# A change to a kernel

A Trainium2 kernel in raw Bass. Each change is traced through the code before it is run; then its result is given, and at the end why.

## The inputs

From the reference program:

~~~python
D_MODEL = 2048
BATCH = 1
SEQ = 256
DEPTH = 1
MIX_WIDTH = D_MODEL
ATTN_WIDTH = MIX_WIDTH // 2
LRU_WIDTH = MIX_WIDTH - ATTN_WIDTH
HEAD_DIM = 64
N_Q_HEADS = ATTN_WIDTH // HEAD_DIM
N_KV_HEADS = 4
Q_PER_KV = N_Q_HEADS // N_KV_HEADS
WINDOW = 128
BLOCK = 128
ROPE_THETA = 10000.0
LRU_BLOCK = 64
N_LRU_BLOCKS = LRU_WIDTH // LRU_BLOCK
CONV_WIDTH = 4
CONV_PAD_LEFT = 2
CONV_PAD_RIGHT = CONV_WIDTH - 1 - CONV_PAD_LEFT
LRU_C = 8.0
PEER_HEADS = 8
PEER_QDIM = 256
PEER_HALF = PEER_QDIM // 2
N_KEYS = 128
N_EXPERTS = N_KEYS * N_KEYS
PEER_TOPK = 16
PEER_CHUNK = 128
EPS = 1e-6
NEG = -1e30
Q_COLS = N_Q_HEADS * HEAD_DIM
KV_COLS = N_KV_HEADS * HEAD_DIM
IN_COLS = Q_COLS + 2 * KV_COLS + 2 * LRU_WIDTH
DEPTH_2 = 2
N_A_LAYERS = DEPTH_2 // 2
N_B_LAYERS = DEPTH_2 - N_A_LAYERS
SSD_EXPAND = 2
SSD_D_INNER = SSD_EXPAND * D_MODEL
SSD_HEAD_DIM = 64
SSD_N_HEADS = SSD_D_INNER // SSD_HEAD_DIM
SSD_N_GROUPS = 8
SSD_HEADS_PER_GROUP = SSD_N_HEADS // SSD_N_GROUPS
def setup_inputs(seed=0):
    out = dict(first_inputs(seed))
    for name, value in second_inputs(seed + 1).items():
        if name != "x":
            out[name + "_2"] = value
    return out
def setup_inputs(seed=0):
    import zlib
    import numpy as np
    out = dict(_drawn_inputs(seed))
    spreads = {}
    factors = {'sink': 8.0,
     'fwd_ba': 8.0,
     'fwd_bx': 8.0,
     'bwd_ba': 8.0,
     'bwd_bx': 8.0,
     'g_attn_out': 4.927,
     'g_lru_out': 5.356,
     'g_ffn': 8.0,
     'ada_b_2': 6.647,
     'ln_g_2': 3.938,
     'ln_b_2': 4.016,
     'a_conv_b_2': 8.0,
     'a_D_2': 8.0,
     'a_norm_g_2': 8.0}
    for name, (base, spread) in spreads.items():
        noise = np.random.default_rng([zlib.crc32(name.encode()), seed]).standard_normal(out[name].shape)
        drawn = base * np.exp(spread * noise) if base else spread * noise
        out[name] = __import__('jax').numpy.asarray(drawn.astype(out[name].dtype))
    for name, factor in factors.items():
        out[name] = (out[name] * factor).astype(out[name].dtype)
    return out
~~~

## The kernel

This version passes the check below. Parts that the changes do not touch are left out, as marked.

~~~python
from contextlib import ExitStack
import numpy as np
import concourse.bass as bass
from concourse import mybir
ALU = mybir.AluOpType
ACT = mybir.ActivationFunctionType
AX = mybir.AxisListType
F32 = mybir.dt.float32
F32R = mybir.dt.float32r
BF16 = mybir.dt.bfloat16
U32 = mybir.dt.uint32
ds = bass.ds
P = 128
S = 256
TT = S // P
D = 2048
KC = D // P
TILE = 1024
# ... lines 19 to 22 left out
QC = NQ * HD
KVC = 2 * NKV * HD
LRU = 1024
LC = LRU // P
# ... lines 27 to 46 left out
PC = Columns()
# ... lines 48 to 55 left out
CC = Columns()
# ... lines 57 to 64 left out
STREAM = [
# ... lines 66 to 70 left out
FIRST_BODY = {}
BODIES = 0
for _name, _n in STREAM:
    FIRST_BODY[_name] = BODIES
    BODIES += _n
NB = dict(STREAM)
# ... lines 77 to 90 left out
        self.eng, self.sem, self.n = eng, sem, 0
# ... lines 92 to 98 left out
    def wait(self, back=0):
# ... lines 100 to 111 left out
def build(nc, a, out):
    ctx = ExitStack()
    with ctx:
# ... lines 115 to 119 left out
        def sem(name):
            if name not in names:
                names[name] = ctx.enter_context(nc.semaphore(name))
            return names[name]
        PS = psum("PS", [P, 8, 512])
        X = sb("X", [P, TT, D])
# ... lines 126 to 137 left out
        xt_hi, xt_lo = xt[:, :, 0, :], xt[:, :, 1, :]
        raw = sb("raw", [P, 4, TILE])
        w_hi = sb("w_hi", [P, 4, TILE], F32R)
        w_lo = sb("w_lo", [P, 4, TILE], F32R)
# ... lines 142 to 146 left out
        pc = sb("pc", [P, PC.n])
        gain = sb("gain", [P, KC])
        diag = sb("diag", [P, TT, P])
        xtmp = sb("xtmp", [P, 2, S])
        second_half = xtmp
        stat = sb("stat", [P, 16])
        silu_c = sb("silu_c", [P, KC])
        mod = sb("mod", [P, 96])
        ident = cc[:, CC["ident"]:CC["ident"] + P]
        ones = cc[:, CC["ones"]:CC["ones"] + P]
        mixer = ExitStack()
        rr = sb("rr", [P, 2, LC, S], F32, mixer)
        convT = sb("convT", [P, LC, S], F32, mixer)
        gateT = sb("gateT", [P, LC, S], F32, mixer)
# ... lines 161 to 163 left out
        sm = sb("sm", [P, 8, 3, 4], F32, mixer)
# ... lines 165 to 174 left out
        wbd = sb("wbd", [P, 4, LC, P], F32, gating)
        gating.close()
        qn = sb("qn", [P, TT, QC], F32, mixer)
        kvn = sb("kvn", [P, TT, KVC], F32, mixer)
# ... lines 179 to 221 left out
        row = sb("row", [P, D], F32, final)
# ... lines 223 to 283 left out
        last = ExitStack()
# ... lines 285 to 293 left out
        after_q.close()
# ... lines 295 to 305 stand in the diff
        z_bank = (7, 4)
        SCORES_AT = (3, 5, 7, 9, 10, 12, 13, 14)
        TURN_AT = tuple(s + 2 for s in SCORES_AT)
# ... lines 309 to 314 stand in the diff
        POOL_BODIES = 12
        GATE_UNITS = [(kind, pair) for kind in (0, 2, 1, 3) for pair in range(LC // 2)]
# ... lines 317 to 340 left out
        def rotate_keys(eng, link, tt):
            rotate(eng, link, tt, kvn[:, tt, 0:NKV * HD], NKV, [kdup[:, tt, :, r, :] for r in range(2)])
        def tile_source(name, j, u, half=0):
            if name[:-1] == "up":
                return a["u_emb"][4 * j + (2 * EB * int(name[-1]) + u)]
            if name[:-1] == "down":
                return a["v_emb"][8 * j + (2 * (EB * int(name[-1]) + u - EB * half) + half)]
# ... lines 348 to 357 stand in the diff
                    sp.wait_ge(lo_done, 4 * (j + FIRST_BODY[name]) + u - 3)
                sp.dma_start(raw[:, u, :], tile_source(name, j, u, half)).then_inc(raw_loaded[u], 16)
            for name, n in STREAM:
# ... lines 361 to 366 left out
                if name == "xbc":
# ... lines 368 to 370 left out
                    sp.wait_ge(sem("decay_done"), 1)
                    sp.dma_start(decay_kept, dts[:, 1, :]).then_inc(sem("decay_stored"), 16)
                    with sp.Fori(10, n) as j:
                        for u in range(4):
                            weight(name, j, u)
                    continue
                start = 0
# ... lines 378 to 383 stand in the diff
                        weight(name, j, u)
            for n, (tt, columns) in enumerate(((0, slice(0, TILE)), (0, slice(TILE, D)), (1, slice(0, TILE)),
                                               (1, slice(TILE, TILE + 512)), (1, slice(TILE + 512, D)))):
                sp.wait_ge(sem("out_ready"), n + 1)
                sp.dma_start(out[:, tt, columns], X[:, tt, columns]).then_inc(sem("stored"), 16)
# ... lines 389 to 396 stand in the diff
            for kind in range(4):
                for half in range(2):
                    pool.dma_start(wbd[64 * half:64 * half + 64, kind, :, 64 * half:64 * half + 64],
                                   a["gate_w"][kind, half]).then_inc(sem("bd_loaded"), 16)
            def low(body, u):
                pool.wait_ge(hi_done, 4 * body + u + 1)
                pool.tensor_tensor(w_lo[:, u, :], raw[:, u, :], w_hi[:, u, :].bitcast(F32), ALU.subtract)\
                    .then_inc(lo_done, 1)
            def lows(name, start=0, end=None):
                if start == 0:
                    pool.wait_ge(lo_done, 4 * (FIRST_BODY[name] + 1))
# ... lines 408 to 473 left out
        def _(pe):
            def three(o, w_h, w_l, x_h, x_l, start, stop):
                pe.matmul(o, w_h, x_h, start=start, stop=False, skip_group_check=True)
                pe.matmul(o, w_h, x_l, start=False, stop=False, skip_group_check=True)
                return pe.matmul(o, w_l, x_h, start=False, stop=stop, skip_group_check=True)
            def spare_products(n, bank, x=xt_hi[:, KC - 1, :]):
                for _ in range(n):
                    pe.matmul(PS[:, bank, 0:S], x[:, 0:P], x, start=True, stop=True,
                              skip_group_check=True)
# ... lines 483 to 489 left out
            def wide_block(name, j, b):
                for h in range(2):
                    u = 2 * b + h
                    pe.wait_ge(lo_done, 4 * j + (4 * FIRST_BODY[name] + u + 1))
# ... lines 494 to 497 left out
            def block_product(name, j, b, o, source=(xt_hi, xt_lo)):
                for h in range(2):
                    u = 2 * b + h
                    pe.wait_ge(lo_done, 4 * j + (4 * FIRST_BODY[name] + u + 1))
                    for k in range(8):
                        w = slice(k * P, k * P + P)
                        last = three(o, w_hi[:, u, w], w_lo[:, u, w],
                                     source[0][:, 8 * h + k, :], source[1][:, 8 * h + k, :],
                                     h == 0 and k == 0, h == 1 and k == 7)
                    last.then_inc(tile_used, 1)
            def channel_blocks(name, free, before):
                with pe.Fori(0, NB[name]) as j:
# ... lines 510 to 531 stand in the diff
                    if c % 4 == 0:
                        pe.wait_ge(sem("rows_scaled"), 4 * n + c // 4 - 3)
                        pe.wait_ge(sem("rows_scaled_too"), 4 * n + c // 4 - 3)
                    if c >= 6:
                        pe.wait_ge(xt_lo_done, KC * n + c - 5)
                    for tt in range(TT):
                        last = pe.transpose(turned_at(name, c)[:, tt * P:tt * P + P], rows[:, tt, c * P:c * P + P], ident)
                    last.then_inc(xt_turned, 1)
                def chunk_products(c):
                    h = c // 8
                    if c % 8 == 0:
                        pe.wait_ge(lo_done, 4 * FIRST_BODY[name] + h + 3)
                    pe.wait_ge(xt_lo_done, KC * n + c + 1)
# ... lines 545 to 580 left out
            def token_columns(tiles, body0, bank0, kpt, after=None, source=(xt_hi, xt_lo)):
                n = 16 // kpt
                for i in range(n):
                    pe.wait_ge(lo_done, tiles + (body0 * 4 + i + 1))
                    for kk in range(kpt):
                        k = i * kpt + kk
                        for tt in range(TT):
                            for g in range(2 // kpt):
# ... lines 589 to 592 left out
                                pe.matmul(o, source[0][:, k, t], w_hi[:, u, c:c + 512], start=k == 0, stop=False)
                                pe.matmul(o, source[1][:, k, t], w_hi[:, u, c:c + 512], start=False, stop=False)
                                last = pe.matmul(o, source[0][:, k, t], w_lo[:, u, c:c + 512],
                                                 start=False, stop=k == KC - 1)
# ... lines 597 to 620 stand in the diff
                pe.wait_ge(dve_free, 2 + DVE_BLOCKS["rec"] + 2 * pair + 2)
                if n >= 2:
                    pe.wait_ge(sem("unit_read"), n - 1)
                for c in range(2):
                    last = pe.matmul(PS[:, 6 + n % 2, c * S:c * S + S], wbd[:, kind, 2 * pair + c, :],
# ... lines 626 to 634 left out
            def gate_half(s):
                b, h = divmod(s, 2)
# ... lines 637 to 643 stand in the diff
                    last = three(PS[:, 2 + b % 2, 0:S], w_hi[:, s % 4, w], w_lo[:, s % 4, w],
                                 xt_hi[:, 8 * h + k, :], xt_lo[:, 8 * h + k, :], h == 0 and k == 0, h == 1 and k == 7)
                last.then_inc(tile_used, 1)
            def turn_heads():
                pe.wait_ge(sem("q_out"), 2)
# ... lines 649 to 690 left out
            for s in range(16):
# ... lines 692 to 694 left out
                if s in VALUES_AT:
                    values(VALUES_AT.index(s))
                if s in TURN_AT:
# ... lines 698 to 704 stand in the diff
            spare_products(8, 7)
            values(7)
# ... lines 707 to 712 left out
            def out_tile(t, rows=range(TT)):
                half, m = t // 16, t % 16
                pe.wait_ge(lo_done, 4 * FIRST_BODY["w_out"] + t + 1)
                if half == 0:
                    pe.wait_ge(sem("y_low"), m + 1)
                for tt in rows:
                    for g in range(2):
                        o = PS[:, 4 * half + 2 * tt + g, :]
                        t_, c = slice(tt * P, tt * P + P), slice(g * 512, g * 512 + 512)
                        pe.matmul(o, y_hi[:, m, t_], w_hi[:, t % 4, c], start=m == 0, stop=False,
                                  skip_group_check=True)
                        pe.matmul(o, y_lo[:, m, t_], w_hi[:, t % 4, c], start=False, stop=False,
                                  skip_group_check=True)
                        last = pe.matmul(o, y_hi[:, m, t_], w_lo[:, t % 4, c], start=False, stop=m == 15,
                                         skip_group_check=True)
                return last
            spare_products(22, 7)
            pe.wait_ge(sem("rstd_done"), 2)
            for c in range(LC):
                for tt in range(TT):
                    last = pe.matmul(PS[:, 4 + c // 2, (c % 2) * S + tt * P:(c % 2) * S + tt * P + P],
# ... lines 734 to 740 stand in the diff
                    pe.wait_ge(sem("lru_root"), 1)
                out_tile(t).then_inc(tile_used, 1)
# ... lines 743 to 752 left out
            pe.wait_ge(act_free, 2 + ACT_BLOCKS["w_pq"])
            wide_blocks("w_pq", sem("halves_added"), WIDE["w_pq"])
            pe.wait_ge(sem("keys_loaded"), 16)
            def score_keys(tt):
                if tt == 0:
                    pe.wait_ge(sem("halves_added"), 2 + WIDE["w_pq"] + 16)
# ... lines 759 to 818 left out
            def down_tile(name, j, u, half, start=False, stop=False, last_block=None, rows=(1, 0)):
                pe.wait_ge(lo_done, 4 * (j + FIRST_BODY[name]) + u + 1)
                pe.wait_ge(stage_lo_done, 4 * j + (CHUNKS[name] + u + 1))
                for tt in rows:
                    if tt == 0 and last_block:
                        pe.wait_ge(act_free, last_block)
                    for g in range(2):
                        o = PS[:, 4 * half + 2 * tt + g, :]
                        t, c = slice(tt * P, tt * P + P), slice(g * 512, g * 512 + 512)
                        pe.matmul(o, st(st_hi, st2_hi, u)[:, t], w_hi[:, u, c], start=start, stop=False,
                                  skip_group_check=True)
                        pe.matmul(o, st(st_lo, st2_lo, u)[:, t], w_hi[:, u, c], start=False, stop=False,
                                  skip_group_check=True)
                        last = pe.matmul(o, st(st_hi, st2_hi, u)[:, t], w_lo[:, u, c], start=False, stop=stop,
                                         skip_group_check=True)
# ... lines 834 to 1020 left out
            wide_blocks("k2", sem("halves_added"), WIDE["k2"])
# ... lines 1022 to 1069 left out
            def head_values(h):
# ... lines 1071 to 1076 left out
                for g in range(DG):
                    for kt in range(2):
                        last = pe.matmul(PS[:, 7, P:2 * P], pT2[:, 3 + 2 * g + kt, :],
                                         v2n[:, kt, h * P + g * 1024:h * P + g * 1024 + P],
                                         start=g == 0 and kt == 0, stop=g == DG - 1 and kt == 1,
                                         skip_group_check=True)
# ... lines 1083 to 1101 left out
            def out_tile(i, rows=range(TT)):
# ... lines 1103 to 1105 left out
                for k in range(2):
                    chunk = 2 * pair + k
                    for tt in rows:
                        o, t, c = PS[:, 2 * part + tt, :], slice(tt * P, tt * P + P), slice(k * 512, k * 512 + 512)
                        pe.matmul(o, o_hi[:, chunk, t], w_hi[:, i % 4, c], start=chunk == 0, stop=False,
                                  skip_group_check=True)
                        pe.matmul(o, o_lo[:, chunk, t], w_hi[:, i % 4, c], start=False, stop=False,
                                  skip_group_check=True)
                        last = pe.matmul(o, o_hi[:, chunk, t], w_lo[:, i % 4, c], start=False, stop=chunk == DH - 1,
                                         skip_group_check=True)
# ... lines 1116 to 1132 left out
        def _(act):
            def high(body, u, first=False):
                act.wait_ge(raw_loaded[u], 16 * (body + 1))
                if not first:
                    act.wait_ge(tile_used, 4 * body + u - 3)
                act.activation(w_hi[:, u, :], raw[:, u, :], ACT.Copy).then_inc(hi_done, 1)
# ... lines 1139 to 1141 left out
            def wide_bodies(name):
                for b in range(2):
                    act.wait_ge(tile_used, 4 * FIRST_BODY[name] + 2 * b + 2)
                    half_out(name, b, b, PAIR_BANKS[name][b]).then_inc(sem("half_out"), 1)
                    act.sem_inc(act_free, 1)
                    high(FIRST_BODY[name] + 1, b + 1)
                high(FIRST_BODY[name] + 1, 3)
                with act.Fori(1, NB[name]) as j:
                    for u in range(4):
                        if u % 2 == 1:
                            act.wait_ge(tile_used, 4 * (j + FIRST_BODY[name]) + u + 1)
                            half_out(name, 2 * j + u // 2, u // 2).then_inc(sem("half_out"), 1)
                            act.sem_inc(act_free, 1)
                        high(j + FIRST_BODY[name] + 1, u)
            def bodies(name, evac=None, start=0, n=None, last=False):
                n = NB[name] if n is None else n
                with act.Fori(start, start + n) as j:
                    for u in range(4):
                        if not last:
                            high(j + FIRST_BODY[name] + 1, u)
# ... lines 1162 to 1173 stand in the diff
                    act.activation(rows[:, 0, columns], X[:, 0, columns], ACT.Copy, scale=stat[:, 12:13])\
                        .then_inc(sem("rows_scaled"), 1)
            def high_ahead(name, c):
                if c == 14:
                    high(FIRST_BODY[name] + 1, 0)
            def balanced(name, scale, bias, ahead):
                n = TURNS[name]
                for c in range(KC):
                    ahead(c)
                    act.wait_ge(xt_turned, KC * n + c + 1)
                    if c % 2:
                        if c > 1:
                            act.wait_ge(xt_lo_done, KC * n + c - 1)
                        act.activation(xtmp[:, 1, :], turned_at(name, c), ACT.Identity, scale=scale[:, c:c + 1],
                                       bias=bias[:, c:c + 1]).then_inc(sem("xt_full"), 1)
                    act.activation(xt_hi[:, c, :], turned_at(name, c), ACT.Identity, scale=scale[:, c:c + 1],
                                   bias=bias[:, c:c + 1]).then_inc(xt_hi_done, 1)
            def root(o, i, scale, eps):
                return act.activation(o, i, ACT.Sqrt, scale=scale, bias=pc[:, PC[eps]:PC[eps] + 1])
# ... lines 1193 to 1215 stand in the diff
                for c in range(2):
                    x, i = PS[:, 6 + n % 2, c * S:c * S + S], 2 * pair + c
                    b = kind * LC + i
                    if kind % 2 == 0:
                        last = act.activation(rr[:, kind // 2, i, :], x, ACT.Sigmoid,
# ... lines 1221 to 1224 left out
            def decays(step):
# ... lines 1226 to 1228 left out
                if step % (2 * LC) < LC:
                    act.activation(aa[:, dr, c, :], rr[:, dr, c, :], ACT.Exp,
                                   scale=spl[:, 7, dr * LC + c:dr * LC + c + 1]).then_inc(sem("decay_taken"), 1)
                else:
                    if c == 0:
                        act.wait_ge(sem("decay_taken"), LC * (dr + 1))
                    last = act.activation(rr[:, dr, c, :], rr[:, dr, c, :], ACT.Tanh,
                                          scale=spl[:, 6, dr * LC + c:dr * LC + c + 1])
# ... lines 1237 to 1245 left out
                    for step in range(4 * i - 32, 4 * i - 28):
                        decays(step)
# ... lines 1248 to 1255 stand in the diff
                if i in (3, 6):
                    dr = i // 6
                    act.wait_ge(sem("one_minus_done"), dr + 1)
# ... lines 1259 to 1277 stand in the diff
                last.then_inc(sem("probs_done"), 1)
            def turned_probs(n):
# ... lines 1280 to 1282 left out
                act.activation(pT[:, :, :].rearrange("p c s -> p (c s)"), PS[:, 4:6, :].rearrange("p b n -> p (b n)"),
                               ACT.Copy).then_inc(sem("pT_done"), 1)
# ... lines 1285 to 1289 left out
            for s in range(16):
                gate_half(s)
                if s == 2:
# ... lines 1293 to 1295 left out
                    act.activation(kT[:, :, :].rearrange("p c s -> p (c s)"),
                                   PS[:, 0:2, :].rearrange("p b n -> p (b n)"), ACT.Copy).then_inc(sem("qkT_done"), 1)
                    act.wait_ge(sem("window_loaded"), 32)
                    act.wait_ge(sem("qkT_done"), 2)
                    act.activation(PS[:, 7, 0:NQ], sinkb[:, :], ACT.Copy).then_inc(sem("sinks_out"), 1)
# ... lines 1301 to 1311 left out
            root(stat[:, 2:4], stat[:, 0:2], 1.0 / QC, "eps").then_inc(sem("rms_root"), 1)
            for c in range(LC):
# ... lines 1314 to 1320 stand in the diff
                act.wait_ge(sem("y_lru_done"), c + 1)
                act.activation(y_hi[:, LC + c, :], convT[:, c, :], ACT.Copy).then_inc(sem("y_high"), 1)
            f = FIRST_BODY["w_out"] + 1
            def half_squares(tt, half, before=0):
                act.wait_ge(sem("x_half"), before + 2 * half + tt + 1)
                act.activation(PS[:, 2 * tt:2 * tt + 2, :].rearrange("p b n -> p (b n)"),
                               X[:, tt, half * TILE:half * TILE + TILE], ACT.Square,
                               accum_out=stat[:, 14 * half + tt:14 * half + tt + 1]).then_inc(sem("x_squared"), 1)
            for t in range(30):
                high(f + t // 4, t % 4)
                if t == 1:
                    act.wait_ge(sem("y_mixed"), 1)
                    act.activation(rr[:, 1, :, :], convT[:, :, :], ACT.Square).then_inc(sem("lru_squared"), 1)
# ... lines 1334 to 1346 left out
            act.wait_ge(sem("rstd_done"), 3)
            for c in range(KC):
# ... lines 1349 to 1351 left out
                act.activation(xt_hi[:, c, :], turned_at("w_pq", c), ACT.Identity,
                               scale=pc[:, PC["g_ffn"] + c:PC["g_ffn"] + c + 1]).then_inc(xt_hi_done, 1)
# ... lines 1354 to 1360 left out
                act.wait_ge(tile_used, 4 * FIRST_BODY["up0"] + 2 * tt + 2)
# ... lines 1362 to 1437 left out
            act.wait_ge(sem("rstd_done"), 4)
# ... lines 1439 to 1560 left out
            for t in range(48):
# ... lines 1562 to 1564 left out
                if 27 <= t < 27 + KC:
# ... lines 1566 to 1569 left out
                    act.activation(xt2_hi[:, c, :], PS[:, 4 + c % 4, 0:S], ACT.Identity,
                                   scale=mod[:, 64 + c:65 + c], bias=mod[:, 48 + c:49 + c]).then_inc(xt_hi_done, 1)
# ... lines 1572 to 1623 left out
        def _(dve):
            link = Chain(dve, dve_link)
            def low(body, u):
                dve.wait_ge(hi_done, 4 * body + u + 1)
                dve.tensor_tensor(w_lo[:, u, :], raw[:, u, :], w_hi[:, u, :].bitcast(F32), ALU.subtract)\
                    .then_inc(lo_done, 1)
# ... lines 1630 to 1641 left out
            def halves_added(name, o, i, b, bank=None):
                dve.wait_ge(sem("half_out"), i + (WIDE[name] + 1))
                link(dve.tensor_tensor(o, PS[:, b if bank is None else bank, 0:S], second_half[:, b, :], ALU.add))
# ... lines 1645 to 1657 stand in the diff
                    dve.tensor_scalar(rows[:, 1, columns], X[:, 1, columns], stat[:, 13:14], None, ALU.mult)\
                        .then_inc(sem("rows_scaled_too"), 1)
            def balanced(name, scale, bias, ahead):
                n = TURNS[name]
                for c in range(KC):
                    ahead(c)
                    if c % 2 == 0:
                        dve.wait_ge(xt_hi_done, KC * n + c + 1)
                        if c:
                            dve.wait_ge(xt_lo_done, KC * n + c - 1)
                        link(dve.tensor_scalar(xtmp[:, 0, :], turned_at(name, c), scale[:, c:c + 1], bias[:, c:c + 1],
                                               ALU.mult, ALU.add))
                    else:
                        dve.wait_ge(sem("xt_full"), 8 * (n - 2) + c // 2 + 1)
                        dve.wait_ge(xt_hi_done, KC * n + c + 1)
                    dve.tensor_tensor(xt_lo[:, c, :], xtmp[:, c % 2, :], xt_hi[:, c, :].bitcast(F32), ALU.subtract)\
                        .then_inc(xt_lo_done, 1)
# ... lines 1675 to 1679 left out
                last.then_inc(sem("rstd_done"), 1)
            def row_scales(n):
                dve.wait_ge(sem("rms_root"), n + 2)
                dve.reciprocal(stat[:, 12:14], stat[:, 2:4]).then_inc(sem("rstd_done"), 1)
                dve.wait_ge(sem("rstd_done"), n + 2)
            def softplus_parts(o, x, e, t1, t2, t3, twin=None):
                def first():
# ... lines 1687 to 1706 left out
            def convolve(o, src, weight, centre, bias=None):
# ... lines 1708 to 1711 left out
                for t in range(4):
                    d = t - centre
                    if d < 0:
# ... lines 1715 to 1738 stand in the diff
            link(dve.tensor_scalar(half_b[:, :], pc[:, PC["gate_b"]:PC["gate_b"] + 4 * LC], 0.5, None, ALU.mult))
            link(dve.tensor_scalar(spl[:, 6, :], spl[:, 5, :], 8.0, None, ALU.mult))
            dve.tensor_scalar(spl[:, 7, :], spl[:, 5, :], -8.0, None, ALU.mult).then_inc(sem("spl_done"), 1)
            bodies("rec", recurrent, 1, NB["rec"] - 1)
# ... lines 1743 to 1774 left out
            def queries_rotated(tt):
                dve.wait_ge(sem("q_out"), tt + 1)
                rotate_queries(dve, link, tt)
# ... lines 1778 to 1785 stand in the diff
            for i in range(8):
                low(f + i // 4, i % 4)
# ... lines 1788 to 1791 left out
            def maxima(n):
# ... lines 1793 to 1806 left out
                dve.tensor_scalar(sm[:, n, 0, :], sm[:, n, 0, :], -1.0, None, ALU.mult).then_inc(sem("max_done"), 1)
            def head_rows(n):
# ... lines 1809 to 1811 left out
                link(dve.reciprocal(sm[:, n, 1, :], sm[:, n, 1, :]))
                dve.wait_ge(sem("pv_done"), n + 1)
                o = yn[:, tt, g * S:(g + 1) * S].rearrange("p (i r d) -> p r i d", i=2, r=2)
                dve.tensor_tensor(o, PS[:, 6, 0:S].rearrange("p (r i d) -> p r i d", r=2, i=2),
                                  sm[:, n, 1, :].rearrange("p (r i) -> p r i", r=2).unsqueeze(3)
# ... lines 1817 to 1822 stand in the diff
                    head_rows(VALUES_AT.index(s))
                if s in SCORES_AT:
# ... lines 1825 to 1830 stand in the diff
            for c in range(LC):
                dve.wait_ge(sem("y_high"), 2 * (c // 2) + 2)
                dve.scalar_tensor_tensor(y_lo[:, c, :], PS[:, 4 + c // 2, (c % 2) * S:(c % 2) * S + S],
                                         pc[:, PC["g_attn"] + c:PC["g_attn"] + c + 1],
                                         y_hi[:, c, :].bitcast(F32), ALU.mult, ALU.subtract).then_inc(sem("y_low"), 1)
            dve.wait_ge(sem("gate_done"), 1)
            dve.tensor_tensor(convT[:, :, :], rr[:, 0, :, :], gateT[:, :, :], ALU.mult).then_inc(sem("y_mixed"), 1)
# ... lines 1838 to 1870 left out
            dve.wait_ge(sem("x_squared"), 6)
# ... lines 1872 to 1880 left out
                dve.scalar_tensor_tensor(xt_lo[:, c, :], turned_at("w_pq", c), pc[:, PC["g_ffn"] + c:PC["g_ffn"] + c + 1],
                                         xt_hi[:, c, :].bitcast(F32), ALU.mult, ALU.subtract).then_inc(xt_lo_done, 1)
# ... lines 1883 to 2042 left out
            def down_stage(quarter, n_before=0, spreading=False, sums=None, products=True, next_spread=None, more=False):
# ... lines 2044 to 2059 left out
                first = 1 if spreading else 3
# ... lines 2061 to 2114 left out
            dve.wait_ge(sem("x_squared"), 10)
# ... lines 2116 to 2133 left out
            def convolved_body(j, banks=(0, 1)):
                for b in range(2):
# ... lines 2136 to 2139 left out
                    convolve(cbuf[:, b, :], PS[:, banks[b], 0:S], lambda t: pc[:, ds(4 * i + (PC["a_conv_w"] + t), 1)], 3)
                    dve.sem_inc(dve_free, 1)
                    dve.sem_inc(sem("conv_done"), 1)
            def rows_scaled(tt):
                dve.wait_ge(sem("rows_loaded"), 16)
# ... lines 2145 to 2151 stand in the diff
            link(dve.tensor_scalar(dtt[:, 1, :], PS[hp, 2, 0:S], pc[hp, PC["dt_bias"]:PC["dt_bias"] + 1], None, ALU.add))
            dve.scalar_tensor_tensor(dtt[:, 0, :], dtt[:, 1, :], -1.0, dtt[:, 1, :], ALU.mult, ALU.min).then_inc(sem("dt_abs"), 1)
# ... lines 2154 to 2156 left out
            first, second = softplus_parts(dts[:, 0, :], dtt[:, 1, :], dtp[:, 0, :], dtt[:, 0, :], dtp[:, 2, :], dtt[:, 2, :],
# ... lines 2158 to 2203 left out
            def gate(c):
# ... lines 2205 to 2288 left out
            A_PARTS = ((0, 1024, 0, 2), (1024, 512, 4, 1), (1536, 512, 6, 1))
            def part_product(part, tt):
                first, n, bank, step = A_PARTS[part]
# ... lines 2292 to 2583 left out
    pc = np.zeros((P, PC.n), f)
# ... lines 2585 to 2648 left out
~~~

## The check

Each version is built for the chip and then run in the instruction-level simulator with its race detector on. The run must end, and the outputs must be finite and agree with the reference within bounds. A version can fail by a data race, a semaphore race, a deadlock, NaN or inf, wrong values, a read of memory that it has not written, or a refusal by the build. The simulator fills memory that was never written with NaN and refuses most reads of bytes that still belong to an earlier tile.

## Change 1, to the kernel above

~~~diff
--- before.py
+++ after.py
@@ -295,11 +295,11 @@
         raw_loaded = [sem(f"raw_loaded{u}") for u in range(4)]
         hi_done, lo_done, tile_used = sem("hi_done"), sem("lo_done"), sem("tile_used")
         stage_hi_done, stage_lo_done = sem("stage_hi_done"), sem("stage_lo_done")
-        consts_loaded, params_loaded = sem("consts_loaded"), sem("params_loaded")
+        consts_loaded, params_loaded, gains_loaded = sem("consts_loaded"), sem("params_loaded"), sem("gains_loaded")
         x_loaded = [sem(f"x_loaded{tt}") for tt in range(TT)]
         xt_turned, xt_hi_done, xt_lo_done = sem("xt_turned"), sem("xt_hi_done"), sem("xt_lo_done")
         act_free, dve_free = sem("act_free"), sem("dve_free")
-        ACT_BLOCKS = {"gate": 0, "w_pq": 8, "up0": 24, "up1": 56, "up2": 88, "up3": 120, "z": 152, "k2": 184, "q2": 208}
+        ACT_BLOCKS = {"w_pq": 0, "up0": 16, "up1": 48, "up2": 80, "up3": 112, "z": 144, "k2": 176, "q2": 200}
         DVE_BLOCKS = {"rec": 0, "xbc": 8}
         WIDE = {"w_pq": 0, "xbc": 16, "k2": 64}
         CHUNKS = {"down0": 0, "down1": 64, "down2": 128, "down3": 192, "a_out": 256}
@@ -309,6 +309,7 @@
         PROBS_AT = SCORES_AT[:1] + tuple(max(s, t) for s, t in zip(SCORES_AT[1:], TURN_AT))
         VALUES_AT = tuple(t + 1 for t in TURN_AT)
         ROWS_AT = {0: (0, 1), 3: (2,), 6: (3,)}
+        FIRST_TILES_AT = (4, 8, 13)
         PAIR_BANKS = {"w_pq": (6, 7), "xbc": (5, 6), "k2": (6, 7)}
         TURN_BANKS = {"w_pq": (0, 1, 2, 3, 4, 5), "xbc": (0, 1, 2, 3, 4, 7), "k2": (0, 1, 2, 3, 4, 5)}
         TURNS = {"w_pq": 1, "xbc": 2, "k2": 3}
@@ -348,10 +349,10 @@
             return a[name][4 * j + u]
         @block.sync
         def _(sp):
-            sp.dma_start(X[:, 0, :], a["x"][:, 0, :]).then_inc(x_loaded[0], 16)
-            sp.dma_start(pc[:, :], a["pc"]).then_inc(params_loaded, 16)
-            sp.dma_start(X[:, 1, :], a["x"][:, 1, :]).then_inc(x_loaded[1], 16)
             sp.dma_start(cc[:, :], a["cc"]).then_inc(consts_loaded, 16)
+            for tt in range(TT):
+                sp.dma_start(X[:, tt, :], a["x"][:, tt, :]).then_inc(x_loaded[tt], 16)
+            sp.dma_start(pc[:, 0:KC], a["pc"][:, 0:KC]).then_inc(gains_loaded, 16)
             def weight(name, j, u, half=0):
                 first = name == STREAM[0][0] and type(j) is int
                 if not first:
@@ -378,6 +379,8 @@
                 if name == STREAM[0][0]:
                     for u in range(4):
                         weight(name, 0, u)
+                        if u == 0:
+                            sp.dma_start(pc[:, KC:], a["pc"][:, KC:]).then_inc(params_loaded, 16)
                     start = 1
                 with sp.Fori(start, n) as j:
                     for u in range(4):
@@ -389,8 +392,9 @@
             sp.wait_ge(sem("stored"), 80)
         @block.gpsimd
         def _(pool):
+            pool.memset(stat[:, 11:12], 1.0).then_inc(sem("bd_zero"), 1)
             pool.memset(wbd[:, :, :, :], 0.0).then_inc(sem("bd_zero"), 1)
-            pool.wait_ge(sem("bd_zero"), 1)
+            pool.wait_ge(sem("bd_zero"), 2)
             pool.wait_ge(lo_done, 4)
             pool.dma_start(cw[:, :], a["cw"]).then_inc(sem("window_loaded"), 16)
             pool.dma_start(sinkb[:, :], a["sink"].partition_broadcast(P)).then_inc(sem("window_loaded"), 16)
@@ -510,22 +514,29 @@
                     for b in range(2):
                         pe.wait_ge(free, 2 * j + before + b + 1)
                         block_product(name, j, b, PS[:, b, 0:S])
-            def first_blocks():
-                for h in range(2):
-                    pe.wait_ge(lo_done, 4 * FIRST_BODY["rec"] + h + 1)
-                    for k in range(8):
-                        pe.wait_ge(xt_lo_done, max(8 * h + k, 8) + 1)
-                        w = slice(k * P, k * P + P)
-                        last = three(PS[:, 0, 0:S], w_hi[:, h, w], w_lo[:, h, w],
-                                     xt_hi[:, 8 * h + k, :], xt_lo[:, 8 * h + k, :],
-                                     h == 0 and k == 0, h == 1 and k == 7)
-                    last.then_inc(tile_used, 1)
-                pe.wait_ge(dve_free, DVE_BLOCKS["rec"] + 2)
-                block_product("rec", 0, 1, PS[:, 1, 0:S])
-                with pe.Fori(1, NB["rec"]) as j:
-                    for b in range(2):
-                        pe.wait_ge(dve_free, 2 * j + DVE_BLOCKS["rec"] + b + 1)
-                        block_product("rec", j, b, PS[:, b, 0:S])
+            def first_turn(c, tt):
+                last = pe.transpose(PS[:, 1 + c % 7, tt * P:tt * P + P], X[:, tt, c * P:c * P + P], ident)
+                if tt == 1:
+                    last.then_inc(xt_turned, 1)
+            def first_block():
+                for k in range(KC):
+                    if k % 8 == 0:
+                        pe.wait_ge(lo_done, 4 * FIRST_BODY["rec"] + k // 8 + 1)
+                    pe.wait_ge(xt_lo_done, k + 1)
+                    w = slice(k % 8 * P, k % 8 * P + P)
+                    last = three(PS[:, 0, 0:S], w_hi[:, k // 8, w], w_lo[:, k // 8, w], xt_hi[:, k, :], xt_lo[:, k, :],
+                                 k == 0, k == KC - 1)
+                    if k % 8 == 7:
+                        last.then_inc(tile_used, 1)
+                    if k + 7 < KC:
+                        for tt in range(TT):
+                            first_turn(k + 7, tt)
+            def spread_rstd():
+                pe.wait_ge(sem("rstd_done"), 1)
+                for tt in range(TT):
+                    last = pe.matmul(PS[:, 2, tt * P:tt * P + P], ones, diag[:, tt, :], start=True, stop=True,
+                                     skip_group_check=True)
+                last.then_inc(sem("rstd_spread"), 1)
             def turned_pair(name, rows):
                 n = TURNS[name]
                 def turn_chunk(c):
@@ -597,24 +608,25 @@
                     last.then_inc(tile_used, 1)
                     if after:
                         after(i)
-            def first_turn():
-                for c in range(KC):
-                    if c >= 8:
-                        pe.wait_ge(xt_lo_done, c - 7)
-                    for tt in range(TT):
-                        last = pe.matmul(PS[:, c % 8, tt * P:tt * P + P], X[:, tt, c * P:c * P + P], diag[:, tt, :],
-                                         start=True, stop=True)
-                    last.then_inc(xt_turned, 1)
-            pe.wait_ge(sem("bd_zero"), 1)
-            for _ in range(9):
-                pe.matmul(PS[:, 7, 0:S], wbd[:, 0, 0, :], wbd[:, 0, 0:2, :].rearrange("p a b -> p (a b)"),
-                          start=True, stop=True, skip_group_check=True)
+            pe.wait_ge(sem("bd_zero"), 2)
+            def zero_products(n):
+                for _ in range(n):
+                    pe.matmul(PS[:, 0, 0:S], wbd[:, 0, 0, :], wbd[:, 0, 0:2, :].rearrange("p a b -> p (a b)"),
+                              start=True, stop=True, skip_group_check=True)
+            zero_products(4)
             pe.wait_ge(consts_loaded, 16)
             for tt in range(TT):
                 pe.wait_ge(x_loaded[tt], 16)
-            pe.wait_ge(sem("rstd_done"), 1)
-            first_turn()
-            first_blocks()
+                for c in range(7):
+                    first_turn(c, tt)
+                zero_products(4 - 2 * tt)
+            first_block()
+            block_product("rec", 0, 1, PS[:, 1, 0:S])
+            spread_rstd()
+            with pe.Fori(1, NB["rec"]) as j:
+                for b in range(2):
+                    pe.wait_ge(dve_free, 2 * j + DVE_BLOCKS["rec"] + b + 1)
+                    block_product("rec", j, b, PS[:, b, 0:S])
             pe.wait_ge(sem("bd_loaded"), 128)
             def gate_unit(n):
                 kind, pair = GATE_UNITS[n]
@@ -637,7 +649,7 @@
                 if h == 0 and b < 2:
                     pe.wait_ge(sem("q_out"), 2)
                 elif h == 0:
-                    pe.wait_ge(act_free, ACT_BLOCKS["gate"] + b + 1)
+                    pe.wait_ge(sem("gate_scaled"), b - 1)
                 pe.wait_ge(lo_done, 4 * FIRST_BODY["gate"] + s + 1)
                 for k in range(8):
                     w = slice(k * P, k * P + P)
@@ -698,7 +710,7 @@
                     turn_probs(TURN_AT.index(s))
                 if s in SCORES_AT:
                     scores(SCORES_AT.index(s))
-            pe.wait_ge(act_free, 2 + ACT_BLOCKS["gate"] + 7)
+            pe.wait_ge(sem("gate_scaled"), 7)
             spare_products(16, 2)
             values(6)
             turn_probs(7)
@@ -734,7 +746,7 @@
                                      yn[:, tt, c * P:c * P + P], diag[:, tt, :], start=True, stop=True)
                 if c % 2:
                     last.then_inc(sem("y_turned"), 1)
-            pe.wait_ge(act_free, 2 + ACT_BLOCKS["gate"] + 8)
+            pe.wait_ge(sem("gate_scaled"), 8)
             pe.wait_ge(sem("scores_read"), 8)
             for t in range(30):
                 if t == 16:
@@ -1162,12 +1174,6 @@
                         if evac and u % 2 == 1:
                             act.wait_ge(tile_used, 4 * (j + FIRST_BODY[name]) + u + 1)
                             evac(2 * j + u // 2, u // 2)
-            def first_turned(ahead):
-                for c in range(KC):
-                    ahead(c)
-                    act.wait_ge(xt_turned, c + 1)
-                    act.activation(xt_hi[:, c, :], PS[:, c % 8, 0:S], ACT.Identity,
-                                   scale=pc[:, PC["g_mix"] + c:PC["g_mix"] + c + 1]).then_inc(xt_hi_done, 1)
             def scaled_rows(name, rows, c):
                 for piece in ROWS_AT.get(c, ()):
                     columns = slice(piece * 512, piece * 512 + 512)
@@ -1193,23 +1199,31 @@
             def first_root():
                 act.activation(stat[:, 10:11], stat[:, 11:12], ACT.Sqrt)
             act.sem_inc(act_free, 2)
-            act.wait_ge(sem("root_operand"), 1)
+            act.wait_ge(sem("bd_zero"), 1)
             first_root()
-            for tt in range(TT):
+            def first_squares(tt):
                 act.wait_ge(x_loaded[tt], 16)
-                act.activation(PS[:, 0:4, :].rearrange("p b n -> p (b n)"), X[:, tt, :], ACT.Square,
+                act.activation(rr[:, 0, :, :].rearrange("p c s -> p (c s)"), X[:, tt, :], ACT.Square,
                                accum_out=stat[:, tt:tt + 1]).then_inc(sem("x_squared"), 1)
-                act.wait_ge(sem("x_squared"), tt + 1)
+            first_squares(0)
+            act.wait_ge(gains_loaded, 16)
+            for c in range(KC):
+                if c in FIRST_TILES_AT:
+                    high(0, FIRST_TILES_AT.index(c), first=True)
+                act.wait_ge(xt_turned, c + 1)
+                act.activation(xt_hi[:, c, :], PS[:, 1 + c % 7, 0:S], ACT.Identity,
+                               scale=pc[:, PC["g_mix"] + c:PC["g_mix"] + c + 1]).then_inc(xt_hi_done, 1)
+            high(0, 3, first=True)
+            act.wait_ge(sem("x_squared"), 1)
+            first_squares(1)
             act.wait_ge(params_loaded, 16)
+            act.wait_ge(sem("x_squared"), 2)
             root(stat[:, 2:4], stat[:, 0:2], 1.0 / D, "eps").then_inc(sem("rms_root"), 1)
-            def first_high(c):
-                if c % 4 == 2:
-                    high(0, c // 4, first=True)
-            first_turned(first_high)
             act.wait_ge(sem("lam_ready"), 1)
             act.activation(spl[:, 1, :], spl[:, 1, :], ACT.Exp).then_inc(sem("lam_exp"), 1)
             bodies("rec")
             act.wait_ge(sem("spl_done"), 1)
+            act.wait_ge(sem("rstd_done"), 1)
             def gate_unit(n):
                 kind, pair = GATE_UNITS[n]
                 act.wait_ge(sem("unit_done"), n + 1)
@@ -1248,8 +1262,8 @@
             act.wait_ge(tile_used, 4 * f + 12)
             act.wait_ge(sem("unit_done"), 16)
             for tt in range(TT):
-                act.activation(qn[:, tt, :], PS[:, 2 + 2 * tt:4 + 2 * tt, :].rearrange("p b n -> p (b n)"), ACT.Copy)\
-                    .then_inc(sem("q_out"), 1)
+                act.activation(qn[:, tt, :], PS[:, 2 + 2 * tt:4 + 2 * tt, :].rearrange("p b n -> p (b n)"), ACT.Copy,
+                               scale=stat[:, 12 + tt:13 + tt]).then_inc(sem("q_out"), 1)
             f = FIRST_BODY["kv"] + 1
             for i in range(8):
                 high(f + i // 4, i % 4)
@@ -1259,19 +1273,16 @@
                     act.activation(rr[:, dr, :, :], rr[:, dr, :, :], ACT.Sqrt,
                                    bias=pc[:, PC["tiny"]:PC["tiny"] + 1]).then_inc(sem("root_done"), 1)
             act.wait_ge(tile_used, 4 * f + 4)
-            act.activation(kvn[:, :, :], PS[:, 0:2, :], ACT.Copy).then_inc(sem("kv_out"), 1)
+            for tt in range(TT):
+                act.activation(kvn[:, tt, :], PS[:, tt, :], ACT.Copy, scale=stat[:, 12 + tt:13 + tt])\
+                    .then_inc(sem("kv_out"), 1)
             def gate_half(s):
-                b, h = divmod(s, 2)
                 high(FIRST_BODY["gate"] + s // 4 + 1, s % 4)
-                if h == 0:
-                    return
-                act.wait_ge(tile_used, 4 * FIRST_BODY["gate"] + s + 1)
-                act.activation(gateT[:, b, :], PS[:, 2 + b % 2, 0:S], ACT.Copy).then_inc(act_free, 1)
             def probs(n):
                 act.wait_ge(sem("max_done"), n + 1)
                 if n:
                     act.wait_ge(sem("p_turned"), n)
-                act.activation(sm[:, n, 1, :], sm[:, n, 1, :], ACT.Exp).then_inc(sem("sink_exp"), 1)
+                act.activation(sm[:, n, 1, :], sm[:, n, 1, :], ACT.Exp)
                 for i in range(4):
                     last = act.activation(pr[:, i, :], sc[:, i, :], ACT.Exp, bias=sm[:, n, 0, i:i + 1],
                                           accum_out=sm[:, n, 2, i:i + 1])
@@ -1314,7 +1325,7 @@
                 act.wait_ge(sem("y_turned"), c // 2 + 1)
                 act.activation(y_hi[:, c, :], PS[:, 4 + c // 2, (c % 2) * S:(c % 2) * S + S], ACT.Copy,
                                scale=pc[:, PC["g_attn"] + c:PC["g_attn"] + c + 1]).then_inc(sem("y_high"), 1)
-            act.wait_ge(act_free, 2 + ACT_BLOCKS["gate"] + 8)
+            act.wait_ge(sem("gate_scaled"), 8)
             flat_gate = gateT[:, :, :].rearrange("p c s -> p (c s)")
             act.activation(flat_gate, flat_gate, ACT.Gelu_apprx_tanh).then_inc(sem("gate_done"), 1)
             def recurrent_high(c):
@@ -1645,13 +1656,6 @@
                 dve.sem_inc(sem("halves_added"), 1)
             def banks(first, n):
                 return PS[:, first:first + n, :].rearrange("p b n -> p (b n)")
-            def first_turned(ahead):
-                for c in range(KC):
-                    ahead(c)
-                    dve.wait_ge(xt_hi_done, c + 1)
-                    dve.scalar_tensor_tensor(xt_lo[:, c, :], PS[:, c % 8, 0:S], pc[:, PC["g_mix"] + c:PC["g_mix"] + c + 1],
-                                             xt_hi[:, c, :].bitcast(F32), ALU.mult, ALU.subtract)\
-                        .then_inc(xt_lo_done, 1)
             def scaled_rows(name, rows, c):
                 for piece in ROWS_AT.get(c, ()):
                     columns = slice(piece * 512, piece * 512 + 512)
@@ -1715,24 +1719,31 @@
                         link(dve.scalar_tensor_tensor(o[:, -d:S], src[:, 0:S + d], weight(t), o[:, -d:S], ALU.mult, ALU.add))
                     if d > 0:
                         link(dve.scalar_tensor_tensor(o[:, 0:S - d], src[:, d:S], weight(t), o[:, 0:S - d], ALU.mult, ALU.add))
-            dve.memset(stat[:, 11:12], 1.0).then_inc(sem("root_operand"), 1)
             dve.sem_inc(dve_free, 2)
             dve.sem_inc(sem("halves_added"), 2)
+            dve.wait_ge(gains_loaded, 16)
+            for c in range(KC):
+                if c in FIRST_TILES_AT:
+                    low(0, FIRST_TILES_AT.index(c))
+                dve.wait_ge(xt_hi_done, c + 1)
+                dve.scalar_tensor_tensor(xt_lo[:, c, :], PS[:, 1 + c % 7, 0:S], pc[:, PC["g_mix"] + c:PC["g_mix"] + c + 1],
+                                         xt_hi[:, c, :].bitcast(F32), ALU.mult, ALU.subtract).then_inc(xt_lo_done, 1)
+            low(0, 3)
             dve.wait_ge(consts_loaded, 16)
             dve.wait_ge(params_loaded, 16)
             row_norms(1)
-            def first_low(c):
-                if c % 4 == 3:
-                    low(0, c // 4)
-            first_turned(first_low)
+            rstd_row = xtmp[:, 1, :]
+            dve.wait_ge(sem("rstd_spread"), 1)
+            link(dve.tensor_copy(rstd_row, PS[:, 2, 0:S]))
             lam = pc[:, PC["lam"]:PC["lam"] + 2 * LC]
             link(dve.tensor_scalar(spl[:, 0, :], lam, -1.0, None, ALU.mult))
             dve.scalar_tensor_tensor(spl[:, 1, :], lam, -1.0, lam, ALU.mult, ALU.min).then_inc(sem("lam_ready"), 1)
             def recurrent(i, b):
+                link(dve.tensor_tensor(PS[:, b, 0:S], PS[:, b, 0:S], rstd_row, ALU.mult))
                 convolve(one(convT, i), PS[:, b, 0:S], lambda t: pc[:, ds(4 * i + (PC["conv_w"] + t), 1)], 2,
                          pc[:, ds(i + PC["conv_b"], 1)])
                 dve.sem_inc(dve_free, 1)
-            recurrent.links = 4
+            recurrent.links = 5
             bodies("rec", recurrent, 0, 1)
             dve.wait_ge(sem("lam_exp"), 1)
             softplus(spl[:, 5, :], spl[:, 0, :], spl[:, 1, :], spl[:, 2, :], spl[:, 3, :], spl[:, 4, :])
@@ -1778,8 +1789,8 @@
             kv_work = {0: lambda: decay_squares(1), 1: lambda: one_minus(1), 2: lambda: queries_rotated(0),
                        4: lambda: queries_rotated(1)}
             def keys_rotated():
-                dve.wait_ge(sem("kv_out"), 1)
                 for tt in range(TT):
+                    dve.wait_ge(sem("kv_out"), tt + 1)
                     rotate_keys(dve, link, tt)
                 dve.sem_inc(sem("rope_done"), 1)
             kv_work[6] = keys_rotated
@@ -1817,6 +1828,10 @@
                                   .to_broadcast([P, 2, 2, HD]), ALU.mult).then_inc(sem("attn_out"), 1)
             def both_directions():
                 link(dve.tensor_tensor(rr[:, 0, :, :], rr[:, 0, :, :], rr[:, 1, :, :], ALU.add))
+            def gate_out(b):
+                dve.wait_ge(tile_used, 4 * FIRST_BODY["gate"] + 2 * b + 2)
+                dve.tensor_tensor(gateT[:, b, :], PS[:, 2 + b % 2, 0:S], rstd_row, ALU.mult)\
+                    .then_inc(sem("gate_scaled"), 1)
             gate_work = {3: lambda: scan(0), 5: lambda: drive(1), 7: lambda: scan(1), 8: both_directions}
             for s in range(16):
                 if s in VALUES_AT:
@@ -1825,6 +1840,8 @@
                     maxima(SCORES_AT.index(s))
                 if s in gate_work:
                     gate_work[s]()
+                if s % 2:
+                    gate_out(s // 2)
             head_rows(6)
             head_rows(7)
             row_norms(2)
@@ -2145,7 +2162,7 @@
                 dve.wait_ge(sem("rows_scaled"), 8)
                 dve.wait_ge(sem("rows_scaled_too"), 8)
                 dve.wait_ge(xt_turned, 3 * KC)
-                dve.tensor_tensor(X[:, tt, :], X[:, tt, :], row[:, :], ALU.mult).then_inc(sem("x3_done"), 1)
+                dve.tensor_tensor(X[:, tt, :], X[:, tt, :], row[:, :], ALU.mult)
             hp = slice(0, SHEADS)
             convolved_body(0, PAIR_BANKS["xbc"])
             dve.wait_ge(sem("dt_product"), 1)
~~~

### Trace

1. Hunks in order.
- Semaphore `gains_loaded` is added; `ACT_BLOCKS` loses `gate` and later entries drop by 8; `FIRST_TILES_AT = (4, 8, 13)` is new.
- SP: `cc`, both `X` halves, `pc[:, 0:KC]`, weight 0, `pc[:, KC:]`, then weights 1 to 3.
- Pool: memset of `stat[:, 11:12]`, a second `bd_zero` increment.
- PE: plain transposes of `X` into banks 1 to 7, `first_block` in bank 0, `spread_rstd` in bank 2, gate waits on `gate_scaled`.
- ACT: squares go to `rr[:, 0]`, a merged first loop, `qn` and `kvn` scaled by `stat[:, 12+tt]`, two `kv_out`, gate evacuation and `sink_exp` removed.
- DVE: merged first loop, `rstd_row = xtmp[:, 1, :]`, an in-place multiply in `recurrent` with `links` 5, `gate_out`, `x3_done` removed.

2. Normalisation algebra. The old turn multiplied `X` by `diag`, which scaled each token. The new turn uses `ident`, so all four projections need the factor afterwards. For `rec`: `PS[:, b, 0:S] * rstd_row` before the convolution and its bias. For q and kv: tokens lie on partitions, so `scale=stat[:, 12 + tt:13 + tt]` is right. For gate: `gate_out` multiplies by `rstd_row` before Gelu. `spread_rstd` multiplies `ones` by `diag[:, tt, :]`, which puts rstd of token n in column n on every partition. Every consumer gets the factor exactly once.

3. First loads. Does anything read `pc` early? ACT and DVE wait `gains_loaded` 16 and read `PC["g_mix"]+c`. That is covered only if `g_mix` starts at column 0; the column list is left out. `eps` is read by `root` after `params_loaded` 16. The two `pc` transfers have disjoint columns and separate semaphores. PE waits `consts_loaded` before using `ident`, and DVE waits it before `row_norms(1)`.

4. `bd_zero`. Pool increments for `stat[:, 11:12]` first, then `wbd`. ACT waits 1 and reads only `stat`; PE and Pool wait 2. Could the second memset supply the 1? The Trainium skill says each Q7 core handles its own share and starts N+1 after its own share of N, and an instruction completes when all eight cores are done. All cores finishing the second memset implies they finished the first, so value 1 means `stat` is written.

5. First loop, checked for a cycle. PE turns chunks 0 to 6 into banks 1 to 7, with `xt_turned` only at `tt == 1`, so ACT at c=0 waits 1 and finds both halves. At k=0 PE waits `lo_done` 1 and `xt_lo_done` 1. ACT reaches c=4, runs `high(0, 0)`; DVE at c=4 runs `low(0, 0)`. Neither needs chunk 7, so k=0 proceeds and turns chunk 7 into bank 1. At k=8 PE needs `lo_done` 2: ACT runs `high(0, 1)` at c=8 before it waits `xt_turned` 9, and DVE follows. At c=13 `high(0, 2)` likewise waits only on the load. At k=15 nothing is turned. The loop ends.

6. Bank reuse there. Chunk k+7 goes to bank `1 + k%7` after `xt_lo_done` k+1, which DVE raises after its own read and after `xt_hi_done` k+1 from ACT. Both readers are finished. Bank 0 holds only PE writes until the product ends; zero products precede the `start` of the real group. The transposes that interleave with the accumulating group touch banks 1 to 7, and the Trainium skill's PSUM page limits the clear to one bank, so the bank 0 sum survives.

7. `block_product("rec", 0, 1, PS[:, 1, 0:S])` has lost its `dve_free` wait. Bank 1 last held chunk 14; PE waited `xt_lo_done` 15 at k=14. It needs `lo_done` 3 and 4, which come from c=13 and `low(0, 3)` with no dependency back on this product. Bank 2 last held chunk 15, covered by the wait at k=15.

8. The rstd chain. ACT runs `first_squares(1)`, `root`, then waits `lam_ready`. DVE runs `row_norms(1)`, waits `rstd_spread`, copies bank 2, then raises `lam_ready`. PE reaches `spread_rstd` after block 1 and needs `rstd_done` 1. The chain ACT root, DVE norms, PE spread, DVE copy, ACT exp is acyclic. PE's `Fori` at j=1, b=0 waits `dve_free` 3, initial 2 plus one block, which DVE raises after the bank 2 copy; q's later writes to bank 2 are therefore ordered.

9. Does `row_norms` fill `stat[:, 12:14]`? Its lines are left out apart from `last.then_inc(sem("rstd_done"), 1)`. ACT waits `rstd_done` 1 before using those columns, and `row_scales` keeps the same quantity in `stat[:, 12:14]`. Nothing printed contradicts it, but the write itself is unseen. `first_squares` writes all 2048 elements of `rr[:, 0]`, 8 × 256, and waits `x_squared` 1 before rewriting it.

10. `recurrent`. The new multiply has one PSUM input and one SBUF input with an fp32 PSUM output, which is legal for VectorE. It goes through `link`, and so counts: a centre tap, three others and this one make 5. `dve_free` is raised after all of them, so PE cannot overwrite the bank during the in-place write.

11. `rstd_row` lifetime. `xtmp[:, 1, :]` is also `second_half`. The printed other writers are `balanced` (TURNS 2 and 3) and wide-body work, both after the gate. ACT waits `gate_scaled` 8 before Gelu, so its later writes follow the last `gate_out` read. `diag` is rewritten by `row_norms(2)` only after DVE waited `rstd_spread`.

12. Gate waits. The old PE threshold `b + 1` on a semaphore primed with 2 equals b−1 evacuations, the new value. At b=2 PE needs `gate_scaled` 1 from DVE s=1, whose `gate_out(0)` needs PE halves 0 and 1. At b=3 it needs 2 from DVE s=3, after `maxima(0)`, which needs PE scores at s=3. In general DVE s=2b−3 depends on PE stages at or below 2b−3. At the end `gate_scaled` 7 frees bank 2 (block 6) for `spare_products(16, 2)`, while block 7 is in bank 3; `gate_scaled` 8 precedes `out_tile`. DVE raises it at s=15 before `head_rows(6)`. No cycle.

13. ACT in the gate stage. `gate_half(s)` now only converts a tile and waits `tile_used` through half s. `probs(0)` at s=3 needs DVE `maxima(0)`, which precedes DVE's `gate_out(1)`; DVE's earlier `gate_out(0)` needs only halves 0 and 1. PE's half s+4 needs ACT stage s. That order is consistent through s=15.

14. Counters. Eight gate increments leave `act_free`, and each later entry drops by 8: `w_pq` 8 to 0, `q2` 208 to 200. `keys_rotated` waits `kv_out` 1 then 2, and each `kvn[:, tt, :]` takes bank tt, 512 columns. Any unseen PE wait on `kv_out` cannot be judged.

15. Removed increments. `sink_exp` and `x3_done` have no printed waiter. The sink exponent precedes the four `Exp` calls on ACT, a strict FIFO by the Trainium skill, and the last raises `probs_done`. Names added (`gains_loaded`, `gate_scaled`, `rstd_spread`) equal names removed (`root_operand`, `sink_exp`, `x3_done`), so the semaphore total is unchanged.

16. `wbd`. Pool's DMA overwrites it after `lo_done` 4. DVE's `low(0, 3)` follows c=15, which follows `xt_turned` 16, after every zero product. The reads are ordered.

17. No printed line yields a fault. The riskiest new access is `stat[:, 12+tt]` for q and kv, ordered by `act.wait_ge(sem("rstd_done"), 1)`; the unseen parts are that column and the position of `g_mix`. The forecast is a pass.

Verdict before the run: it passes the check (chance of passing: 77 in 100).

### Result

The version passed the check. It also gave the right result on a Trainium2 chip.

## Why change 1 passed

A near version failed with a semaphore race:

~~~text
SemaphoreRace: Activation (I-13711) waits for semaphore $110 params_loaded >= 16, which can be met by SP (I-55) (incremented it to 16) and also by SP (I-57) (incremented it to 32): on hardware the wait may pass after either.
~~~

From that version to this one (the hunks that bear on the fault; 3 others are left out):

~~~diff
--- before.py
+++ after.py
@@ -296,5 +296,5 @@
         hi_done, lo_done, tile_used = sem("hi_done"), sem("lo_done"), sem("tile_used")
         stage_hi_done, stage_lo_done = sem("stage_hi_done"), sem("stage_lo_done")
-        consts_loaded, params_loaded = sem("consts_loaded"), sem("params_loaded")
+        consts_loaded, params_loaded, gains_loaded = sem("consts_loaded"), sem("params_loaded"), sem("gains_loaded")
         x_loaded = [sem(f"x_loaded{tt}") for tt in range(TT)]
         xt_turned, xt_hi_done, xt_lo_done = sem("xt_turned"), sem("xt_hi_done"), sem("xt_lo_done")
@@ -353,5 +353,5 @@
             for tt in range(TT):
                 sp.dma_start(X[:, tt, :], a["x"][:, tt, :]).then_inc(x_loaded[tt], 16)
-            sp.dma_start(pc[:, 0:KC], a["pc"][:, 0:KC]).then_inc(params_loaded, 16)
+            sp.dma_start(pc[:, 0:KC], a["pc"][:, 0:KC]).then_inc(gains_loaded, 16)
             def weight(name, j, u, half=0):
                 first = name == STREAM[0][0] and type(j) is int
@@ -1206,5 +1207,5 @@
                                accum_out=stat[:, tt:tt + 1]).then_inc(sem("x_squared"), 1)
             first_squares(0)
-            act.wait_ge(params_loaded, 16)
+            act.wait_ge(gains_loaded, 16)
             for c in range(KC):
                 if c in FIRST_TILES_AT:
@@ -1216,5 +1217,5 @@
             act.wait_ge(sem("x_squared"), 1)
             first_squares(1)
-            act.wait_ge(params_loaded, 32)
+            act.wait_ge(params_loaded, 16)
             act.wait_ge(sem("x_squared"), 2)
             root(stat[:, 2:4], stat[:, 0:2], 1.0 / D, "eps").then_inc(sem("rms_root"), 1)
@@ -1719,8 +1720,7 @@
                     if d > 0:
                         link(dve.scalar_tensor_tensor(o[:, 0:S - d], src[:, d:S], weight(t), o[:, 0:S - d], ALU.mult, ALU.add))
-            dve.memset(stat[:, 11:12], 1.0).then_inc(sem("root_operand"), 1)
             dve.sem_inc(dve_free, 2)
             dve.sem_inc(sem("halves_added"), 2)
-            dve.wait_ge(params_loaded, 16)
+            dve.wait_ge(gains_loaded, 16)
             for c in range(KC):
                 if c in FIRST_TILES_AT:
@@ -1731,5 +1731,5 @@
             low(0, 3)
             dve.wait_ge(consts_loaded, 16)
-            dve.wait_ge(params_loaded, 32)
+            dve.wait_ge(params_loaded, 16)
             row_norms(1)
             rstd_row = xtmp[:, 1, :]
~~~

The easiest place to break is the split load of `pc`. SP sends `pc[:, 0:KC]` early and `pc[:, KC:]` after the first weight tile, and nothing waits between the two.

In the near version both added 16 to `params_loaded`. ACT waited for 16 before reading the `g_mix` scales, and for 32 before `root`. The message says the wait for 16 "can be met by SP (I-55)" or "also by SP (I-57)". Those are likely the two `pc` transfers, since the threshold and the counts 16 and 32 match them.

The Trainium skill's DMA page supplies the chip rule. Up to 16 engines finish independently, so two DMAs in flight on one semaphore can fill each other's count. A count of 16 then does not prove the first columns landed.

Here `.then_inc(gains_loaded, 16)` gives the first transfer its own semaphore, and both ACT and DVE use `wait_ge(gains_loaded, 16)`. The second transfer is the only printed source of `params_loaded`, so its waits drop from 32 to 16. DVE's first wait had the same form in the near version, though the message names only Activation. That the near version misreads on a chip was not run. The passing version was also right on the chip.

The trace in hindsight. The forecast was right. Step 3 decided it: ACT and DVE wait `gains_loaded` 16, while the rest of `pc` has "separate semaphores". It recorded that fact without naming the hazard of two transfers sharing one count, and step 17 ranked `stat[:, 12+tt]` as riskiest instead. Steps 3, 9 and 14 rested on left-out lines: the column of `g_mix`, the write of `stat[:, 12:14]` and the unseen waits on `kv_out`; step 10's "centre tap" is also unprinted. The pass settles those for this build, and the chip run gave the right result as well.

To carry over. When a DMA load is split so that an early part can be used first, check that each part in flight has its own semaphore and that every reader's threshold on both semaphores was recounted.
